# A change to a kernel

A Trainium2 kernel in raw Bass. Each change is traced through the code before it is run; then its result is given, and at the end why.

## The inputs

From the reference program:

~~~python
D_MODEL = 1024
BATCH = 1
SEQ = 256
DEPTH = 2
GRID_W = 64
CTX_LEN = 256
ROPE_THETA = 10000.0
NORM_EPS = 1e-6
SUBLN_EPS = 1e-5
LN_EPS = 1e-5
Q_BLOCK = 128
A_GROUPS = 8
A_WIDTH = D_MODEL // 2
A_GROUP_DIM = A_WIDTH // A_GROUPS
A_CHUNK = 128
B_HEADS = 4
B_HEAD_DIM = 64
B_V_DIM = 2 * B_HEAD_DIM
B_WIDTH = B_HEADS * B_V_DIM
B_QK = B_HEADS * 2 * B_HEAD_DIM
EVEN_IN = 3 * A_WIDTH + 2 * B_QK + 2 * B_WIDTH
EVEN_MIX = A_WIDTH + B_WIDTH
EVEN_SPLITS = (A_WIDTH, 2 * A_WIDTH, 3 * A_WIDTH, 3 * A_WIDTH + B_QK,
               3 * A_WIDTH + 2 * B_QK, 3 * A_WIDTH + 2 * B_QK + B_WIDTH)
C_HEADS = 8
C_NOPE = 128
C_ROPE = 64
C_V = 128
C_Q_RANK = 256
C_KV_RANK = 128
C_WIDTH = C_HEADS * C_V
ODD_IN = C_Q_RANK + C_KV_RANK + C_ROPE + C_WIDTH
ODD_SPLITS = (C_Q_RANK, C_Q_RANK + C_KV_RANK, C_Q_RANK + C_KV_RANK + C_ROPE)
N_EVEN = (DEPTH + 1) // 2
N_ODD = DEPTH // 2
F32 = jnp.float32
HEAD_DIM = 64
HEADS_A = 8
HEADS_B = 8
HEADS_C = 8
WIDTH = HEADS_A * HEAD_DIM
def setup_inputs(seed=0):
    out = dict(first_inputs(seed))
    for name, value in second_inputs(seed + 1).items():
        if name != "x":
            out[name + "_2"] = value
    return out
def setup_inputs(seed=0):
    import zlib
    import numpy as np
    out = dict(_drawn_inputs(seed))
    spreads = {}
    factors = {'norm_w': 8.0,
     'ada_b': 5.768,
     'a_bs': 8.0,
     'a_ln_w': 8.0,
     'a_ln_b': 8.0,
     'b_lq1': 8.0,
     'b_lk1': 4.053,
     'b_lq2': 189.136,
     'b_lk2': 8.0,
     'b_subln_w': 8.0,
     'c_q_norm_w': 8.0,
     'c_wq_b': 2.697,
     'c_kv_norm_w': 8.0,
     'final_w': 2.702,
     'norm_gain_2': 4.118,
     'forget_bias_2': 2.866}
    for name, (base, spread) in spreads.items():
        noise = np.random.default_rng([zlib.crc32(name.encode()), seed]).standard_normal(out[name].shape)
        drawn = base * np.exp(spread * noise) if base else spread * noise
        out[name] = __import__('jax').numpy.asarray(drawn.astype(out[name].dtype))
    for name, factor in factors.items():
        out[name] = (out[name] * factor).astype(out[name].dtype)
    return out
~~~

## The kernel

This version passes the check below. Parts that the changes do not touch are left out, as marked.

~~~python
from contextlib import ExitStack
import numpy as np
import concourse.bass as bass
import concourse.mybir as mybir
F32 = mybir.dt.float32
F32R = mybir.dt.float32r
I32 = mybir.dt.int32
ALU = mybir.AluOpType
ACT = mybir.ActivationFunctionType
AX_X = mybir.AxisListType.X
P = 128
D = 1024
KT = D // P
SEQ = 256
TOK = 512
LAT, CTX = slice(0, SEQ), slice(SEQ, TOK)
NORMED, EARLY = (LAT, CTX), (CTX, LAT)
# ... lines 18 to 28 left out
HEADS, HEAD_DIM, WIDTH = 8, 64, 512
IDX0 = 12 * WIDTH
MISC0 = IDX0 + 512
N_FEW = 8 + 8
N_SMALL = 64 + N_FEW
# ... lines 34 to 43 left out
K_AXC, K_AXS, K_PRC, K_PRS, K_ID, K_MASK, K_CUM, K_END = 0, 256, 512, 768, 1024, 1152, 1408, 1664
# ... lines 45 to 95 left out
    last = {"av": "act", "au": "act", "bv": "act", "bq": "act", "bk": "act", "az": "dve", "bz": "dve", "eout": "dve",
            "ckv": "act", "kr": "act", "cq": "act", "cz": "dve", "oout": "dve",
            "qi": "act", "q": "act", "k": "act", "g": "dve", "out": "dve"}
# ... lines 99 to 121 left out
ADA_COLS = 256
ADA_FIRST, ADA_ALL, NADA_RAW = 8, 24, 4
# ... lines 124 to 240 left out
TB, NT2 = len(TR1), len(TR2)
# ... lines 242 to 245 left out
assert NT2 % 2 == 0 and len(TR1_OF) == TB and len(TR2_OF) == NT2
assert L1_PAIR[L1_IN - 1] == NPAIR1 - 1
def weight_source(t, name, i, layer=None):
# ... lines 249 to 278 left out
    if name == "misc":
        return cols(w, MISC0, N_SMALL)
# ... lines 281 to 298 left out
def build_program(nc, t, out):
    with ExitStack() as ctx:
        def sb(name, shape, dt=F32):
            return ctx.enter_context(nc.sbuf_tensor(name, shape, dt))
        def ps(name, shape):
            return ctx.enter_context(nc.psum_tensor(name, shape, F32))
        def sem(name):
            return ctx.enter_context(nc.semaphore(name))
        with nc.sbuf_tensor("ada_raw", [P, NADA_RAW, KT, ADA_COLS], F32) as ada_raw, \
# ... lines 308 to 314 stand in the diff
        w_hi, w_lo = sb("w_hi", [P, NSPLIT, WEL], F32R), sb("w_lo", [P, NSPLIT, WEL], F32R)
        work = sb("work", [P, 12288])
        const = sb("const", [P, K_END])
        ones = sb("ones", [P, P])
        vec = sb("vec", [P, V_END])
        mod = sb("mod", [P, 2, NADA, 2])
        amod = sb("amod", [P, 2, 2, KT])
        cond = sb("cond", [P, KT, 2])
        pick2 = sb("pick2", [P, 2])
# ... lines 324 to 330 stand in the diff
        shuf, cosx = terms2[:, 0, :], terms2[:, 1, :]
        ntmp = sb("ntmp", [P, 4, SEQ])
        rs_v = ntmp[:, 0:2, :].rearrange("p a n -> p (a n)")
        rs_t = terms2[:, :, :].rearrange("p a n -> p (a n)")
        rs = sb("rs", [P, TOK])
        col = sb("col", [P, 4, 4])
        gain2_0 = sb("gain2_0", [P, KT])
        small = sb("small", [P, 64])
        lamt = tanh[:, 0, 0:4 * B_HEAD_DIM].rearrange("p (j d) -> p j d", j=4)
        lnst = sb("lnst", [P, 4, 8])
        eps_rms, eps_ln = sb("eps_rms", [P, 1]), sb("eps_ln", [P, 1])
        ident = const[:, K_ID:K_ID + P]
        mask = const[:, K_MASK:K_MASK + SEQ]
        cum = const[:, K_CUM:K_CUM + SEQ]
# ... lines 345 to 355 left out
        ws_raw = prob[:, :, :].rearrange("p a (g q) -> p (a g) q", q=P)
# ... lines 357 to 363 left out
        mix_o = [w[:, 0:C_HEADS * SEQ].rearrange("p (h n) -> p h n", h=C_HEADS) for w in (m_hi, m_lo)]
        ckv_o, cq_o = expd[:, 0, :], expd[:, 1, :].rearrange("p (k n) -> p k n", k=2)
        kvn_hi, kvn_lo = m_hi[:, 2048:2560], m_lo[:, 2048:2560]
        cqn_hi = m_hi[:, 2560:3072].rearrange("p (k n) -> p k n", k=2)
        cqn_lo = m_lo[:, 2560:3072].rearrange("p (k n) -> p k n", k=2)
# ... lines 369 to 381 left out
        decay_rest = work[:, 11648:11904]
        wf = work[:, 11904:11936].rearrange("p (i c) -> p i c", i=2)
        lf = work[:, 11936:11952].rearrange("p (i c) -> p i c", i=2)
        lfa = work[:, 11952:11968].rearrange("p (i c) -> p i c", i=2)
        top8 = work[:, 12000:12016]
# ... lines 387 to 393 stand in the diff
        fbias = sb("fbias", [P, LAYERS_2, HEADS])
# ... lines 395 to 403 stand in the diff
        landed = [sem(f"landed{i}") for i in range(NRAW)]
        x_in = [sem(f"x_in{n}") for n in range(4)]
        vec_in, ident_in, const_in, ws_in, ln_in, lam_in, misc_in, stored = (
            sem("vec_in"), sem("ident_in"), sem("const_in"), sem("ws_in"), sem("ln_in"), sem("lam_in"),
            sem("misc_in"), sem("stored"))
# ... lines 409 to 411 left out
        ada_in = [[sem(f"ada_in{half}{j}") for j in range(NADA_RAW)] for half in range(2)]
# ... lines 413 to 417 left out
        tr_done, tr_free = sem("tr_done"), sem("tr_free")
# ... lines 419 to 430 left out
        sc_done, max_set, exp_set, prob_set = sem("sc_done"), sem("max_set"), sem("exp_set"), sem("prob_set")
# ... lines 432 to 439 left out
        ctx_bank = [sc[:, 1, 0:SEQ], tr[:, 0, 0:SEQ], tr[:, 1, 0:SEQ]]
        ctx_sums, ctx_rows = ac[:, 2:4], sc[:, 1, CTX]
        q_sums, kv_sums = ac[:, 8:10], ac[:, 16:20]
        q_stat, kv_stat = lnst[:, 0:3, 0:2], lnst[:, 0:3, 4:8]
        misc_hi, misc_lo, misc_mm, misc_set = sem("misc_hi"), sem("misc_lo"), sem("misc_mm"), sem("misc_set")
# ... lines 445 to 454 left out
        block = ctx.enter_context(nc.Block())
        def bank(g):
            return pj[:, g % NBANK, :]
        def layer_gain(lay, k):
            c = V_GAIN2 + KT * lay + k
# ... lines 460 to 467 stand in the diff
            use = TB + lay * NT2 + TR2_OF[("mt", (half, n))]
            tiles = (slice(None), slice(4 * half, 4 * half + 4), token_tile(EARLY[lay], n))
            return use, tr[:, use % 2, :].rearrange("p (m q) -> p m q", m=4), h_hi[tiles], h_lo[tiles]
        def y_bank(i, half):
            return (tr, sc)[half][:, i, :]
# ... lines 473 to 492 left out
        def ada_bank(n):
            if n >= ADA_FIRST:
                return bank(G1_OF[("ada", n)]), bank(G1_OF[("adat", n)])
            place = (sc[:, 1, :], ac[:, :])[n % 2]
# ... lines 497 to 530 left out
        def split_pieces(r):
            name, n = chunk_at(r), flat_len(r)
            src, (hi, lo) = raw[:, r % NRAW, :], split_slot(r)
            if name == "kr":
                twice = src[:, 0:n].rearrange("p (k a m) -> p k a m", k=KT, a=1).broadcast_to([P, KT, 2, C_ROPE])
# ... lines 536 to 549 left out
        def _(sp):
            sp.dma_start(const[:, K_ID:K_ID + P], t["consts"][:, K_ID:K_ID + P]).then_inc(ident_in, 16)
# ... lines 552 to 560 left out
            def load_ada(n):
                if n >= NADA_RAW:
                    sp.wait_ge(*sums_ready(n - NADA_RAW))
                q = ADA_QUANTUM[n]
                c0 = ADA_COLS * (q % 12)
                src = t["ada_w"][q // 12].rearrange("(k p) m -> p k m", p=P)[:, :, c0:c0 + ADA_COLS]
                for half in range(2):
                    tiles = slice(4 * half, 4 * half + 4)
                    sp.dma_start(ada_raw[:, n % NADA_RAW, tiles, :], src[:, tiles, :])\
                        .then_inc(ada_in[half][n % NADA_RAW], 16)
# ... lines 571 to 578 left out
            for r in range(3, RB + LAYERS_2 * C2):
# ... lines 580 to 582 left out
                if r == 6:
                    for a, b in ((0, K_ID), (K_ID + P, K_END)):
                        sp.dma_start(const[:, a:b], t["consts"][:, a:b]).then_inc(const_in, 16)
                    for j, name in enumerate(("b_lq1", "b_lk1", "b_lq2", "b_lk2")):
                        sp.dma_start(lamt[:, j, :], t[name].broadcast_to([P, B_HEAD_DIM])).then_inc(lam_in, 16)
                    for lay in range(LAYERS_2):
                        sp.dma_start(fbias[:, lay, :], t["forget_bias_2"][lay:lay + 1].broadcast_to([P, HEADS]))\
                            .then_inc(lam_in, 16)
                    sp.dma_start(lnw, t["a_ln_w"].broadcast_to([P, A_WIDTH])).then_inc(ln_in, 16)
                    sp.dma_start(lnb, t["a_ln_b"].broadcast_to([P, A_WIDTH])).then_inc(ln_in, 16)
                    by_half = t["a_bs"][0].rearrange("(m e) q -> e m q", e=2)
                    for e in range(2):
                        sp.dma_start(bias_s.rearrange("p (m q) -> p m q", m=4)[64 * e:64 * e + 64],
                                     by_half[e:e + 1].broadcast_to([64, 4, P])).then_inc(ln_in, 16)
# ... lines 597 to 603 left out
        def _(pool):
            pool.memset(cond32[:], 0.0).then_inc(cond_zero, 1)
# ... lines 606 to 608 left out
            pool.wait_ge(tr_done, TB)
            pool.dma_start(misc_raw, weight_source(t, "misc", 0, 0)).then_inc(misc_in, 16)
            for lay in range(1, LAYERS_2):
                pool.wait_ge(misc_lo, lay)
                pool.dma_start(misc_raw, weight_source(t, "misc", 0, lay)).then_inc(misc_in, 16)
        @block.scalar
        def _(act):
# ... lines 616 to 620 left out
            def split_hi(r):
# ... lines 622 to 626 left out
                for src, hi, _ in split_pieces(r):
                    last = nc.scalar.activation(hi, src, ACT.Copy)
# ... lines 629 to 633 left out
            def norm_hi(u, k, cols, shift):
                act.wait_ge(n_tmp, u + 1)
                if shift is None:
                    nc.scalar.activation(h_hi[:, k, cols], ntmp[:, u % 4, :], ACT.Copy).then_inc(n_hi, 1)
                else:
                    nc.scalar.activation(h_hi[:, k, cols], ntmp[:, u % 4, :], ACT.Identity,
                                         bias=shift).then_inc(n_hi, 1)
            def turned(use, dst, src):
                act.wait_ge(tr_done, use + 1)
                nc.scalar.activation(dst, src, ACT.Copy).then_inc(tr_free, 1)
            def early_h_hi(lay, k):
                if k == 0 and lay == 0:
                    act.wait_ge(gain_set, 1)
                nc.scalar.activation(h_hi[:, k, EARLY[lay]], x_t[:, k, LAT], ACT.Copy, scale=layer_gain(lay, k))\
# ... lines 648 to 653 left out
            def ada_evacuate(n):
# ... lines 655 to 658 left out
                nc.scalar.activation(ada_rows[:, n % 2, :], ada_bank(n)[0][:, 0:ADA_COLS], ACT.Copy).then_inc(signal, 1)
# ... lines 660 to 668 left out
            act.wait_ge(tr_free, 1)
# ... lines 670 to 696 left out
            def l0_turned(use):
# ... lines 698 to 711 left out
                else:
# ... lines 713 to 716 left out
                    nc.scalar.activation(expd[:, i % 2, :], src, ACT.Copy, scale=subln).then_inc(tr_free, 1)
            def rope_input(i, dst_scale, src):
                if i >= 2:
                    act.wait_ge(rope_out, i - 1)
                nc.scalar.activation(rope[:, i % 2, :], src, ACT.Copy, scale=dst_scale).then_inc(rope_in, 1)
            def l0_evacuate(c):
# ... lines 723 to 730 left out
                elif kind == "bv":
                    nc.scalar.activation(scr[:, i % 2, :], src, ACT.Copy).then_inc(freed["act"], 1)
                elif kind in ("bq", "bk"):
# ... lines 734 to 737 left out
                    nc.scalar.activation(dst[:, i, CTX], src[:, CTX], ACT.Copy, scale=scale).then_inc(freed["act"], 1)
# ... lines 739 to 753 left out
            def product_hi(i):
                n = MIX_ORDER.index(i)
                act.wait_ge(pr_set, n + 1)
                nc.scalar.activation(m_hi[:, TOK * i:TOK * i + TOK], prod_e[:, n % NMIX, :], ACT.Copy).then_inc(m_hi_set, 1)
            n_turn = TR1_OF[("av", 0)]
            for s in range(L0_IN + L0_DRAIN):
# ... lines 760 to 762 left out
                for u in L0_UNITS.get(s - 2, []):
                    act.wait_ge(pv_done, slot_units(L0_UNITS, u)[-1] + 1)
                    nc.scalar.activation(o_e[:, u // 4, P * (u % 4):P * (u % 4) + P], ac[:, P * (u % 4):P * (u % 4) + P],
                                         ACT.Copy).then_inc(o_set, 1)
# ... lines 767 to 801 left out
            for m in range(KT + 1):
                if m >= 1:
                    cols = slice(0, TOK) if m <= HALVED else LAT
# ... lines 805 to 826 left out
            def l1_turned(use):
                kind, i = TR1[use]
                src = tr[:, use % 2, :]
                act.wait_ge(pv_done, 16 + i // 2)
                turned(use, prob_t[:, i % 2, :], src)
            def l1_evacuate(c):
                for kind, i, engine in chunk_groups(*L1_CHUNKS[c]):
# ... lines 834 to 838 left out
                    if kind == "ckv":
                        act.wait_ge(lat_mm, 1)
                        nc.scalar.activation(scr[:, 0, :], src, ACT.Square).then_inc(lat_sq, 1)
                        nc.scalar.activation(ckv_o, src, ACT.Copy).then_inc(freed["act"], 1)
                    elif kind == "cq":
                        nc.scalar.activation(scr[:, i, 0:SEQ], src[:, 0:SEQ], ACT.Square).then_inc(lat_sq, 1)
                        nc.scalar.activation(cq_o[:, i, :], src[:, 0:SEQ], ACT.Copy).then_inc(freed["act"], 1)
                    elif kind == "kr":
                        rope_input(8, 1.0, src[:, LAT])
                        nc.scalar.activation(kr_o[:, CTX], src[:, CTX], ACT.Copy).then_inc(freed["act"], 1)
# ... lines 849 to 852 left out
                    elif kind == "kn":
                        nc.scalar.activation(kn_o[:, i, :], src, ACT.Copy).then_inc(freed["act"], 1)
                    elif kind == "qn":
                        nc.scalar.activation(qn_o[:, i, :], src[:, 0:SEQ], ACT.Copy, scale=MLA_SCALE).then_inc(freed["act"], 1)
                    elif kind == "qr":
                        j = 9 + i
                        act.wait_ge(rope_out, j - 1)
                        nc.scalar.activation(rope[:, j % 2, :], src[:, 0:SEQ], ACT.Copy, scale=MLA_SCALE)\
                            .then_inc(freed["act"], 1)
            for s in range(L1_IN + L1_DRAIN):
                if 1 <= s < L1_FREE:
                    split_hi(C0 + s + AHEAD)
                while n_turn < TB and TURNS1[n_turn][0] == s - 1 and TR1[n_turn][0] not in PROBS:
# ... lines 866 to 868 left out
                if p is not None:
                    heads, q = slice(p // 2 * 2, p // 2 * 2 + 2), slice(P * (p % 2), P * (p % 2) + P)
                    act.wait_ge(pr_set, 8 + p + 1)
                    nc.scalar.activation(mix_o[0][:, heads, q], prod_o[:, :, q], ACT.Copy).then_inc(m_hi_set, 1)
                if 1 <= s <= L1_IN:
                    l1_evacuate(s - 1)
                if s == LAT_SLOT + 1:
                    act.wait_ge(lat_tmp, 3)
                    nc.scalar.activation(kvn_hi, ntmp[:, 0:2, :].rearrange("p a n -> p (a n)"), ACT.Copy).then_inc(lat_hi, 1)
                if s in L1_NORM:
                    l1_norm_hi(max(KT, L1_NORM[s][0] - 1), L1_NORM[s][1] - 1)
                if s == LAT_SLOT:
                    act.wait_ge(lat_tmp, 2)
                    nc.scalar.activation(cqn_hi, ntmp[:, 2:4, :], ACT.Copy).then_inc(lat_hi, 1)
                if s == L1_IN:
                    split_hi(C0 + s + AHEAD)
                while n_turn < TB and TURNS1[n_turn][0] == s and TR1[n_turn][0] in PROBS:
# ... lines 886 to 897 left out
            for m in range(KT + 1):
                if 1 <= m < KT:
                    split_hi(C0 + L1_IN + m + AHEAD)
                if m >= 1:
# ... lines 902 to 904 left out
                    nc.scalar.activation(scr[:, (m - 1) % 2, SEQ:TOK], x_t[:, m - 1, LAT], ACT.Square,
# ... lines 906 to 908 left out
            for lay in range(LAYERS_2):
                def h_evacuate(c):
                    for kind, i, _ in chunk_groups(*B2_CHUNKS[c]):
# ... lines 912 to 916 left out
                        if kind == "qi":
                            nc.scalar.activation(qi_h[:, i, :], src, ACT.Copy).then_inc(freed["act"], 1)
                        elif kind in ("q", "k"):
                            scale = QK_SCALE if kind == "q" else 1.0
                            if BRANCH_ORDER[i // 4] == FORGET:
                                dst = q_h if kind == "q" else k_h
                                nc.scalar.activation(dst[:, i % NQK, :], src, ACT.Copy, scale=scale).then_inc(freed["act"], 1)
                            else:
                                h_rope_input(rope_free(i), kind == "k", scale, src)
                        elif kind == "v":
# ... lines 927 to 929 left out
                            nc.scalar.activation(v_h[:, n, :], bank(g), ACT.Copy).then_inc(freed["act"], 1)
# ... lines 931 to 943 left out
                def h_rope_input(n, place, scale, src):
                    act.wait_ge(rope_out, ROPES1 + lay * ROPES2 + n)
                    nc.scalar.activation(rope[:, int(place), :], src, ACT.Copy, scale=scale).then_inc(freed["act"], 1)
                def h_turned(use):
                    kind, i = TR2[use]
                    at = TB + lay * NT2 + use
                    src = tr[:, (TB + use) % 2, :]
                    if kind == "misc":
                        turned(at, wf, src[:, 0:2 * N_FEW].rearrange("p (i c) -> p i c", i=2))
                    elif kind == "cf":
                        turned(at, decay_rest[0:N_DECAY, :], src[0:N_DECAY, 0:SEQ])
                    elif kind == "mt":
                        _, tiles, hi, _ = merge_turned(lay, *i)
                        act.wait_ge(tr_done, at + 1)
                        nc.scalar.activation(hi, tiles, ACT.Copy, scale=0.5).then_inc(tr_free, 1)
                    else:
                        if i >= 2:
# ... lines 961 to 970 stand in the diff
                        h_turned(n_turn2)
                        n_turn2 += 1
                    t = PAIR_SLOT.get(s - 3)
                    if t is not None:
                        act.wait_ge(pv2_done, lay * NTRIP + t + 1)
                        nc.scalar.activation(o_h[:, t, :], ac[:, SEQ * (t % 2):SEQ * (t % 2) + SEQ], ACT.Copy).then_inc(o2_set, 1)
                    if s >= 2 and s - 2 < C2 and s <= B2_IN + 1 and B2_CHUNKS[s - 2][0] == "g":
                        i = B2_CHUNKS[s - 2][1]
                        act.wait_ge(og_set, lay * NTRIP + i + 1)
                        nc.scalar.activation(g_hi[:, i, :], ntmp[:, 2 * (i % 2) + 1, :], ACT.Copy).then_inc(g_hi_set, 1)
# ... lines 981 to 1003 left out
                    if t is not None:
                        for u in (2 * t, 2 * t + 1):
                            if u >= 2:
                                act.wait_ge(tr_done, TB + lay * NT2 + TR2_OF[("p", u - 2)] + 1)
# ... lines 1008 to 1013 left out
                        for u in (2 * t, 2 * t + 1):
                            act.wait_ge(recip_set, lay * 24 + u + 1)
                            for i, (a, b) in enumerate(((0, 128), (128, 384))):
                                j = 16 + 2 * (u % 4) + i
                                nc.scalar.activation(expd[:, u % 2, a:b], expd[:, u % 2, a:b], ACT.Copy, scale=small[:, j:j + 1])\
                                    .then_inc(prob2_set, 1)
                for m in range(KT + 1):
                    if 1 <= m < KT:
                        split_hi(pos(B2_IN + m, lay) + AHEAD)
                    if m >= 1:
# ... lines 1024 to 1029 left out
                        if lay == LAYERS_2 - 1:
                            nc.scalar.activation(y_cm[:, m - 1, :], x_t[:, m - 1, LAT], ACT.Copy,
# ... lines 1032 to 1036 left out
            for i in range(2):
                nc.scalar.activation(y_tok[:, i, 512:1024], y_bank(i, 1), ACT.Copy, scale=col[:, 2, i:i + 1]).then_inc(y_act, 1)
# ... lines 1039 to 1041 left out
        def _(dve):
# ... lines 1043 to 1103 left out
            def norm_lo(u, k, cols, shift):
                dve.wait_ge(n_hi, u + 1)
                hi = h_hi[:, k, cols].bitcast(F32)
                if shift is None:
                    nc.vector.tensor_tensor(h_lo[:, k, cols], ntmp[:, u % 4, :], hi, ALU.subtract).then_inc(n_lo, 1)
                else:
                    nc.vector.scalar_tensor_tensor(h_lo[:, k, cols], ntmp[:, u % 4, :], shift, hi, ALU.add,
# ... lines 1111 to 1119 left out
            def rotate_two(src, dst, cos, sin, shuffle):
                dve.wait_ge(rope_out, rotations[0])
                rotations[0] += 1
                cos2, sin2 = (table.rearrange("p (a n) -> p a n", a=1).broadcast_to([P, 2, SEQ]) for table in (cos, sin))
# ... lines 1124 to 1127 left out
            ax_cos, ax_sin = const[:, K_AXC:K_AXC + SEQ], const[:, K_AXS:K_AXS + SEQ]
            pr_cos, pr_sin = const[:, K_PRC:K_PRC + SEQ], const[:, K_PRS:K_PRS + SEQ]
            def early_h_lo(lay, k):
                dve.wait_ge(early_hi, lay * KT + k + 1)
                nc.vector.scalar_tensor_tensor(h_lo[:, k, EARLY[lay]], x_t[:, k, LAT], layer_gain(lay, k),
                                               h_hi[:, k, EARLY[lay]].bitcast(F32), ALU.mult, ALU.subtract).then_inc(early_lo, 1)
            def misc_split_lo(lay):
                dve.wait_ge(misc_hi, lay + 1)
                for src, hi, lo in misc_split:
# ... lines 1137 to 1146 left out
            nc.vector.tensor_scalar(cond32[:, :, 0:2], cond[:], 0.5, None, ALU.mult).then_inc(cond_set, 1)
# ... lines 1148 to 1233 left out
            def head_rsqrt(j):
                dve.wait_ge(tr_free, TR1_OF[("hs", j)] + 1)
# ... lines 1236 to 1241 left out
            def head_end(h):
                dve.wait_ge(tr_free, TR1_OF[("hr", h)] + 1)
                dve.wait_ge(hs_gated, h + 1)
                nc.vector.tensor_tensor(product_place(4 + h), o_e[:, h, :], expd[:, h % 2, :], ALU.mult).then_inc(pr_set, 1)
            for s in range(L0_IN + L0_DRAIN):
# ... lines 1247 to 1265 left out
                if s == LN_STAT:
                    dve.wait_ge(tr_free, TR1_OF[("av", 3)] + 1)
# ... lines 1268 to 1383 left out
            for s in range(L1_IN + L1_DRAIN):
# ... lines 1385 to 1410 left out
                if p is not None:
                    heads, q = slice(p // 2 * 2, p // 2 * 2 + 2), slice(P * (p % 2), P * (p % 2) + P)
# ... lines 1413 to 1427 left out
                if p is not None:
                    heads, q = slice(p // 2 * 2, p // 2 * 2 + 2), slice(P * (p % 2), P * (p % 2) + P)
                    dve.wait_ge(pv_done, 16 + p + 1)
                    nc.vector.scalar_tensor_tensor(
                        prod_o[:, :, q], ac[:, SEQ * (p % 2):SEQ * (p % 2) + SEQ].rearrange("p (e n) -> p e n", e=2), 0.5,
                        x_t[:, heads, SEQ + P * (p % 2):SEQ + P * (p % 2) + P], ALU.mult, ALU.mult).then_inc(pr_set, 1)
                if s in L1_PAIR:
                    for u in (2 * L1_PAIR[s], 2 * L1_PAIR[s] + 1):
# ... lines 1436 to 1440 left out
                        nc.vector.tensor_scalar(prob[:, u % 2, :], expd[:, u % 2, :], small[:, 16 + j:17 + j], None, ALU.mult)\
# ... lines 1442 to 1448 left out
            for m in range(KT + 1):
# ... lines 1450 to 1454 left out
                if m >= 2:
                    add_square(2, m - 2, TOK)
# ... lines 1457 to 1462 left out
            add_square(2, KT - 1, TOK)
            two_norms_rsqrt(2, 2)
            tile_cols = ((0, 128), (128, 384))
            for lay in range(LAYERS_2):
                masks = (mask[:, P:SEQ], mask)
                def h_evacuate(c):
                    for kind, i, _ in chunk_groups(*B2_CHUNKS[c]):
                        g = G2_OF[(kind, i)]
                        if kind == "k" and BRANCH_ORDER[i // 4] != FORGET:
                            dve.wait_ge(*freed_at(g, lay))
                            rotate_two(rope[:, :, :], qk_h[:, i % NQK, :, :], pr_cos, pr_sin, PR_SHUFFLE)
# ... lines 1474 to 1536 left out
                factor = slice(0, SEQ) if lay else slice(SEQ, TOK)
# ... lines 1538 to 1547 left out
                for s in range(B2_IN + B2_DRAIN):
# ... lines 1549 to 1553 left out
                    if s == 1:
                        h_norm(1, 3)
                    if s == 2:
                        h_norm(3, 6)
                    if s == 3:
                        h_norm(6, KT + 1)
# ... lines 1560 to 1566 stand in the diff
                        i = 2 * QI_SLOT[s]
                        dve.wait_ge(*freed_at(G2_OF[("qi", i + 1)], lay))
                        rotate_two(qi_h[:, i:i + 2, :], qi_h[:, i:i + 2, :], pr_cos, pr_sin, PR_SHUFFLE)
                    if lay == 0 and s in X_SLOT:
                        k = X_SLOT[s]
                        dve.wait_ge(x_set, 1)
# ... lines 1573 to 1579 left out
                    if s - 1 in MERGE_TURN:
                        for n in range(2):
                            use, tiles, hi, lo = merge_turned(lay, MERGE_TURN[s - 1], n)
                            dve.wait_ge(tr_free, use + 1)
# ... lines 1584 to 1596 left out
                    if s == FEW_SLOT:
                        dve.wait_ge(tr_free, TB + lay * NT2 + TR2_OF[("misc", 0)] + 1)
# ... lines 1599 to 1616 left out
                    if s == DECAY_SLOT + 1:
                        dve.wait_ge(tr_free, TB + lay * NT2 + TR2_OF[("cf", 0)] + 1)
# ... lines 1619 to 1656 left out
        def _(pe):
            def turn_bank(use):
                if use >= 2:
                    pe.wait_ge(tr_free, use - 1)
            def products(dst, term, first, final):
                lh, ll, rh, rl = term
                nc.tensor.matmul(dst, lh, rh, start=first, stop=False)
                nc.tensor.matmul(dst, lh, rl, start=False, stop=False)
                return nc.tensor.matmul(dst, ll, rh, start=False, stop=final)
            def chunk_terms(kind, i, c, lay):
                wh, wl = split_views(pos(c, lay))
                kt = wh.shape[1]
                if kind in ("av", "au", "bv", "bq", "bk", "az", "bz", "ckv", "kr"):
                    return [(wh[:, k, :], wl[:, k, :], h_hi[:, k, :], h_lo[:, k, :]) for k in range(kt)], TOK
                if kind in ("cq", "cz"):
                    return [(wh[:, k, :], wl[:, k, :], h_hi[:, k, LAT], h_lo[:, k, LAT]) for k in range(kt)], SEQ
                if kind in ("q", "k", "g"):
                    return [(wh[:, k, :], wl[:, k, :], h_hi[:, k, NORMED[lay]], h_lo[:, k, NORMED[lay]]) for k in range(kt)], SEQ
                if kind == "eout":
                    return [(wh[:, k, :], wl[:, k, :], m_hi[:, TOK * k:TOK * k + TOK], m_lo[:, TOK * k:TOK * k + TOK])
                            for k in range(kt)], TOK
                if kind == "oout":
                    return [(wh[:, k, :], wl[:, k, :], m_hi[:, SEQ * k:SEQ * k + SEQ], m_lo[:, SEQ * k:SEQ * k + SEQ])
                            for k in range(kt)], SEQ
                if kind == "kn":
                    a = slice(P * (i % 4), P * (i % 4) + P)
                    return [(wh[:, 0, a], wl[:, 0, a], kvn_hi, kvn_lo)], TOK
                if kind == "vm":
                    a = slice(P * i[1], P * i[1] + P)
                    return [(kvn_hi[:, a], kvn_lo[:, a], wh[:, 0, TOK:2 * TOK], wl[:, 0, TOK:2 * TOK])], TOK
                if kind == "qn":
                    a = slice(P * (i % 2), P * (i % 2) + P)
                    return [(wh[:, k, a], wl[:, k, a], cqn_hi[:, k, :], cqn_lo[:, k, :]) for k in range(kt)], SEQ
                if kind == "qr":
                    a = slice(2 * P, 3 * P)
                    return [(wh[:, k, a], wl[:, k, a], cqn_hi[:, k, :], cqn_lo[:, k, :]) for k in range(kt)], SEQ
                return [(wh[:, k, :], wl[:, k, :], h_hi[:, k, EARLY[lay]], h_lo[:, k, EARLY[lay]]) for k in range(kt)], SEQ
            def project(c, lay=None, part=(0.0, 1.0), moving=None, order=range(KT)):
# ... lines 1695 to 1698 left out
                for kind, i, _ in chunk_groups(*chunks[c]):
                    g = of[(kind, i)]
                    terms, n = chunk_terms(kind, i, c, lay)
                    kt = len(terms)
# ... lines 1703 to 1705 left out
                    for n_k in range(k0, k1):
                        k = order[n_k]
                        if moving is not None:
                            pe.wait_ge(moving[0], moving[1](k))
                        last = products(bank(g)[:, 0:n], terms[k], n_k == 0, n_k == kt - 1)
                    if k1 == kt:
                        last.then_inc(proj_done, 1)
            def project_tokens(c, lay):
# ... lines 1714 to 1720 left out
                for n in range(2):
# ... lines 1722 to 1724 left out
                    for e in range(2):
# ... lines 1726 to 1728 left out
                        else:
                            tok = token_tile(NORMED[lay], n)
                            rows = h_hi[:, k, tok], h_lo[:, k, tok]
                        last = products(bank(g), (*rows, wh[:, e, :], wl[:, e, :]), k == 0, k == kt - 1)
# ... lines 1733 to 1736 left out
            def condition(n):
# ... lines 1738 to 1742 left out
                for half in range(2):
                    pe.wait_ge(ada_in[half][n % NADA_RAW], 16 * (n // NADA_RAW + 1))
                    for c in range(4):
                        last = nc.tensor.matmul(sums[32 * c:32 * c + 32, 0:ADA_COLS], cond32[:, 4 * half + c, :],
# ... lines 1747 to 1774 left out
            nc.tensor.transpose(tr[:, 0, 0:V_END], vec_rows[0:V_END, :], const[0:V_END, K_ID:K_ID + V_END]).then_inc(tr_done, 1)
# ... lines 1776 to 1828 left out
            def l0_values(u):
                h, i = u // 4, u % 4
                tiles = range(4) if i < 2 else range(2, 4)
                pe.wait_ge(tr_free, TR1_OF[("p", u)] + 1)
# ... lines 1833 to 1856 left out
            for s in range(L0_IN + L0_DRAIN):
                units = L0_UNITS.get(s, [])
                if s in (MIX_SLOT, MIX_SLOT + 1):
                    if s == MIX_SLOT:
                        pe.wait_ge(ln_set, 4)
                        pe.wait_ge(tr_free, TR1_OF[("ws", 1)] + 1)
# ... lines 1863 to 1913 left out
            for m, part in ((0, (0.0, early)), (1, (0.0, early)), (0, (early, 1.0)), (1, (early, 1.0))):
                project(L0_IN + m, part=part, moving=ready, order=MIX_ORDER)
            for m in range(2, HALVED):
                project(L0_IN + m, order=MIX_ORDER)
            def half_project(m, cols, dst):
                wh, wl = split_views(pos(L0_IN + m, None))
                for n, k in enumerate(MIX_ORDER):
                    a = slice(TOK * k + cols.start, TOK * k + cols.stop)
                    last = products(dst, (wh[:, k, :], wl[:, k, :], m_hi[:, a], m_lo[:, a]), n == 0, n == KT - 1)
# ... lines 1923 to 1928 left out
            pe.wait_ge(tr_free, TR1_OF[("p1", 0)])
# ... lines 1930 to 1941 left out
            def l1_scores(p):
                hp, q = p // 2, slice(P * (p % 2), P * (p % 2) + P)
# ... lines 1944 to 1950 left out
                for e in range(2):
                    rows = slice(64 * e, 64 * e + 64)
                    last = nc.tensor.matmul(sc[:, e, :], qr_o[rows, hp, q], kr_o[rows, :], start=False, stop=True)
                last.then_inc(sc_done, 1)
            def l1_values(p):
                pe.wait_ge(tr_free, TR1_OF[("p1", 2 * p + 1)] + 1)
# ... lines 1957 to 1959 left out
                for e in range(2):
                    h, c0 = p // 2 * 2 + e, SEQ * (p % 2) + P * e
                    for n in range(4):
                        last = nc.tensor.matmul(ac[:, c0:c0 + P], v_o[:, n, P * h:P * h + P], prob_t[:, e, P * n:P * n + P],
                                                start=(n == 0), stop=(n == 3))
                last.then_inc(pv_done, 1)
            def l1_turn(p):
                for u in (2 * p, 2 * p + 1):
                    turn_probs(TR1_OF[("p1", u)], (prob_set, 16 + u + 1), prob[:, u % 2, :], TOK)
            def latent_spread(dst, stat, nt, value):
                pe.wait_ge(lat_col, value)
                for i in range(nt):
                    last = nc.tensor.matmul(dst[:, P * i:P * i + P], stat[:, 2, i:i + 1].broadcast_to([P, P]), ident,
                                            start=True, stop=True)
                last.then_inc(lat_rs, 1)
            def out_part(tiles, a, b):
                for m in tiles:
                    project(C0 + L1_IN + m, part=(a / KT, b / KT), moving=(m_lo_set, lambda k: 8 + k // 2 * 2 + 2))
            for s in range(L1_IN):
# ... lines 1979 to 1982 left out
                if s < L1_IN:
# ... lines 1984 to 1991 left out
                    if s == 0:
                        for k in range(KT):
                            for c in range(2):
                                project(C0 + c, moving=(n_lo, lambda j: 2 * KT + j + 1), part=(k / KT, (k + 1) / KT))
# ... lines 1996 to 2014 left out
                    elif s == 3:
                        project(C0 + s, part=(0.0, 0.75))
                        pe.wait_ge(ctx_col, 1)
                        for i in range(2):
                            last = nc.tensor.matmul(ctx_rows[:, P * i:P * i + P], col[:, 2, 2 + i:3 + i].broadcast_to([P, P]),
# ... lines 2020 to 2022 left out
                    elif s >= 2:
                        project(C0 + s, moving=ready)
# ... lines 2025 to 2042 left out
            for lay in range(LAYERS_2):
                def turn2_bank(use):
                    if use >= 2:
                        pe.wait_ge(tr_free, TB + lay * NT2 + use - 1)
                    return tr[:, (TB + use) % 2, :]
                HALVES = (slice(0, 64), slice(64, 128))
                def index_scores(m):
                    pe.wait_ge(rope_out, ROPES1 + lay * ROPES2 + ROPE_ORDER.index(("qi", m // 2)) + 1)
                    pe.wait_ge(neg_set, lay * 48 + 4 * (m + 1))
                    for e, rows in enumerate(HALVES):
                        nc.tensor.matmul(sc[:, e, 0:128], qi_h[rows, m, 0:P], ki_h[rows, 0:P], start=True, stop=True)
                    for e, rows in enumerate(HALVES):
                        last = nc.tensor.matmul(sc[:, e, 128:384], qi_h[rows, m, P:SEQ], ki_h[rows, :], start=True, stop=True)
                    last.then_inc(is_done, 1)
                def pair_scores(pair):
# ... lines 2058 to 2072 left out
                    if forget:
                        for e in range(2):
                            head = 2 * (pair % 4) + e
                            one = pick[0:N_DECAY, head:head + 1].broadcast_to([N_DECAY, P])
# ... lines 2077 to 2079 left out
                def pair_values(pair):
                    pe.wait_ge(tr_free, TB + lay * NT2 + TR2_OF[("p", 2 * pair + 1)] + 1)
# ... lines 2082 to 2084 left out
                        pe.wait_ge(o2_set, lay * NTRIP + pair)
                    c0, v = SEQ * (pair % 2), v_h[:, :, P * (pair % 4):P * (pair % 4) + P]
                    for e, rows in enumerate(HALVES):
                        nc.tensor.matmul(ac[rows, c0:c0 + SEQ], v[:, 0, rows], prob_t[:, e, 0:SEQ], start=True, stop=False)
                    for e, rows in enumerate(HALVES):
                        last = nc.tensor.matmul(ac[rows, c0 + P:c0 + SEQ], v[:, 1, rows], prob_t[:, e, SEQ:384],
# ... lines 2091 to 2109 stand in the diff
                    use = TR2_OF[("mt", (half, n))]
                    bank_t = turn2_bank(use)
                    if half:
                        pe.wait_ge(mg_lo, lay * 4 + n + 1)
                    pe.wait_ge(mg_set, lay * 4 + 2 * half + n + 1)
                    for m in range(4):
                        last = nc.tensor.transpose(bank_t[:, P * m:P * m + P], acc_h[:, n, P * m:P * m + P], ident)
                    last.then_inc(tr_done, 1)
                for s in range(B2_IN):
# ... lines 2119 to 2125 left out
                    ready = None
                    if (kind, i) == ("q", 0):
                        ready = (n_lo, lambda k: 4 * KT + lay * KT + k + 1)
                    if kind in ("v", "merge", "branch"):
                        project_tokens(s, lay)
                    else:
# ... lines 2132 to 2141 stand in the diff
                        pe.wait_ge(lf_set, lay + 1)
                        nc.tensor.matmul(bank_t[0:N_DECAY, 0:SEQ], lf_rows[:, 0, :], cum[:, 0:SEQ], start=True, stop=False)
                        nc.tensor.matmul(bank_t[0:N_DECAY, P:SEQ], lf_rows[:, 1, :], cum[:, 0:P], start=False, stop=True)\
                            .then_inc(tr_done, 1)
                    if s - 1 in PAIR_SLOT:
                        for v in (2 * PAIR_SLOT[s - 1], 2 * PAIR_SLOT[s - 1] + 1):
# ... lines 2148 to 2157 left out
                def turn_output(k):
                    pe.wait_ge(y_gain, k + 1)
                    if k == 0:
                        pe.wait_ge(tr_free, TB + LAYERS_2 * NT2)
# ... lines 2162 to 2167 left out
                project(B2_IN, lay, part=(0.0, 0.5), moving=merged)
# ... lines 2169 to 2172 left out
                project(B2_IN, lay, part=(0.5, 1.0), moving=merged)
# ... lines 2174 to 2206 left out
~~~

## The check

Each version is built for the chip and then run in the instruction-level simulator with its race detector on. The run must end, and the outputs must be finite and agree with the reference within bounds. A version can fail by a data race, a semaphore race, a deadlock, NaN or inf, wrong values, a read of memory that it has not written, or a refusal by the build. The simulator fills memory that was never written with NaN and refuses most reads of bytes that still belong to an earlier tile.

## Change 1, to the kernel above

~~~diff
--- before.py
+++ after.py
@@ -308,7 +308,7 @@
                 nc.sbuf_tensor("cond32", [P, KT, 32], F32) as cond32:
             pass
         m_hi, m_lo = sb("m_hi", [P, KT * TOK], F32R), sb("m_lo", [P, KT * TOK], F32R)
-        few_parts = [sb("few_hi", [P, KT, N_FEW], F32R), sb("few_lo", [P, KT, N_FEW], F32R)]
+        prob = sb("prob", [P, 2, TOK])
         x_t = sb("x_t", [P, KT, TOK])
         h_hi, h_lo = sb("h_hi", [P, KT, TOK], F32R), sb("h_lo", [P, KT, TOK], F32R)
         raw = sb("raw", [P, NRAW, WEL])
@@ -324,7 +324,6 @@
         scr = sb("scr", [P, 2, TOK])
         tanh = sb("tanh", [P, 2, TOK])
         expd = sb("expd", [P, 2, TOK])
-        prob = sb("prob", [P, 2, TOK])
         prob_t = sb("prob_t", [P, 2, TOK])
         rope = sb("rope", [P, 2, SEQ])
         terms2 = sb("terms2", [P, 2, SEQ])
@@ -387,7 +386,8 @@
         vec_rows = scr[:, 0, 0:P]
         relu = tanh[:, :, 0:384]
         ada_rows = tanh[:, 1, :].rearrange("p (a n) -> p a n", a=2)
-        misc_sb = rope[0:N_FEW, 1, :]
+        few_rows = slice(HEAD_DIM, N_SMALL)
+        misc_sb = rope[few_rows, 1, :]
         qi_h, ki_h = x_t[:, 0:4, CTX], x_t[:, 4, CTX]
         g_hi = m_hi[:, 0:NTRIP * SEQ].rearrange("p (t n) -> p t n", t=NTRIP)
         g_lo = m_lo[:, 0:NTRIP * SEQ].rearrange("p (t n) -> p t n", t=NTRIP)
@@ -395,9 +395,8 @@
         pick = sb("pick", [P, HEADS], F32R)
         decays = [h_hi[:, 0, EARLY[lay]] for lay in range(LAYERS_2)]
         misc_raw = prob[:, :, :].rearrange("p a (k m) -> p (a k) m", m=P)[:, :, 0:N_SMALL]
-        key_parts = [w[:, 3072:4096].rearrange("p (k a m) -> p k a m", k=KT, a=2) for w in (m_hi, m_lo)]
-        misc_split = [(misc_raw[:, :, 0:HEAD_DIM].rearrange("p k (a m) -> p k a m", a=1).broadcast_to([P, KT, 2, HEAD_DIM]),
-                       *key_parts), (misc_raw[:, :, HEAD_DIM:N_SMALL], few_parts[0][:], few_parts[1][:])]
+        misc_parts = [w[:, 3072:3072 + KT * N_SMALL].rearrange("p (k m) -> p k m", k=KT) for w in (m_hi, m_lo)]
+        misc_split = [(misc_raw, *misc_parts)]
         y_tok = work[:, 0:2048].rearrange("p (i c) -> p i c", i=2)
         y_cm = work[:, 2048:4096].rearrange("p (k n) -> p k n", k=KT)
         pj, sc, tr, ac = ps("pj", [P, NBANK, 512]), ps("sc", [P, 2, 512]), ps("tr", [P, 2, 512]), ps("ac", [P, 512])
@@ -460,8 +459,6 @@
             return vec[:, c:c + 1] if lay else gain2_0[:, k:k + 1]
         def square_sums(s, nt):
             return sc[:, 1, 0:nt] if s in (2, 3) else ac[:, 0:nt]
-        def few_bank(lay):
-            return tr[0:N_FEW, (TB + lay * NT2 + 1) % 2, 0:SEQ]
         def token_tile(cols, n):
             return slice(cols.start + P * n, cols.start + P * n + P)
         def merge_turned(lay, half, n):
@@ -961,10 +958,11 @@
                             act.wait_ge(pv2_done, lay * NTRIP + i // 2)
                         turned(at, prob_t[:, i % 2, 0:384], src[:, 0:384])
                 split_hi(pos(0, lay) + AHEAD)
-                act.wait_ge(misc_mm, 2 * lay + 2)
-                nc.scalar.activation(ki_h, ac[:, 0:SEQ], ACT.Copy).then_inc(misc_set, 1)
+                act.wait_ge(misc_mm, lay + 1)
                 act.wait_ge(rope_out, ROPES1 + lay * ROPES2)
-                nc.scalar.activation(misc_sb, few_bank(lay), ACT.Copy).then_inc(misc_set, 1)
+                nc.scalar.activation(misc_sb, ac[few_rows, 0:SEQ], ACT.Copy).then_inc(misc_set, 1)
+                nc.scalar.activation(ki_h[0:HEAD_DIM, :], ac[0:HEAD_DIM, 0:SEQ], ACT.Copy)
+                nc.scalar.activation(ki_h[HEAD_DIM:P, :], ac[0:HEAD_DIM, 0:SEQ], ACT.Copy).then_inc(misc_set, 1)
                 n_turn2 = 0
                 for s in range(B2_IN + B2_DRAIN):
                     while n_turn2 < NT2 and TURNS2[n_turn2][0] == s - 1:
@@ -1560,7 +1558,7 @@
                         if lay == 0:
                             nc.vector.tensor_scalar(rs[:, 0:SEQ], sc[:, 0, 0:SEQ], 1.0, None, ALU.mult).then_inc(x_set, 1)
                     if s == KI_SLOT:
-                        dve.wait_ge(misc_set, 2 * lay + 1)
+                        dve.wait_ge(misc_set, 2 * lay + 2)
                         after(nc.vector.tensor_tensor(ki_h, ki_h, sc[:, 0, factor], ALU.mult))
                         rotate(ki_h, ki_h, pr_cos, pr_sin, PR_SHUFFLE)
                     if s in QI_SLOT:
@@ -2091,19 +2089,12 @@
                                                 start=False, stop=True)
                     last.then_inc(pv2_done, 1)
                 pe.wait_ge(misc_lo, lay + 1)
-                key_hi, key_lo = (w[:, 3072:4096].rearrange("p (k m) -> p k m", k=KT) for w in (m_hi, m_lo))
-                few_hi, few_lo = few_parts
-                moving = [(h_hi[:, k, EARLY[lay]], h_lo[:, k, EARLY[lay]]) for k in range(KT)]
-                terms = [(key_hi[:, k, :], key_lo[:, k, :], *moving[k]) for k in range(KT)]
-                few = [(few_hi[:, k, :], few_lo[:, k, :], *moving[k]) for k in range(KT)]
+                small_hi, small_lo = misc_parts
+                terms = [(small_hi[:, k, :], small_lo[:, k, :], h_hi[:, k, EARLY[lay]], h_lo[:, k, EARLY[lay]])
+                         for k in range(KT)]
                 for k in range(KT):
                     pe.wait_ge(early_lo, lay * KT + k + 1)
-                    last = products(ac[:, 0:SEQ], terms[k], k == 0, k == KT - 1)
-                    if k == KT - 1:
-                        last.then_inc(misc_mm, 1)
-                    if k == 0:
-                        pe.wait_ge(tr_free, TB + lay * NT2)
-                    last = products(few_bank(lay), few[k], k == 0, k == KT - 1)
+                    last = products(ac[0:N_SMALL, 0:SEQ], terms[k], k == 0, k == KT - 1)
                 last.then_inc(misc_mm, 1)
                 sum_squares(2 + lay, 2 if lay else 4)
                 def turn_merged(half, n):
@@ -2132,10 +2123,11 @@
                         project(s, lay, moving=ready)
                     if s == 0:
                         bank_t = turn2_bank(TR2_OF[("misc", 0)])
-                        pe.wait_ge(misc_set, 2 * lay + 2)
+                        pe.wait_ge(tr_free, TB + lay * NT2)
+                        pe.wait_ge(misc_set, 2 * lay + 1)
                         for i in range(2):
                             last = nc.tensor.transpose(bank_t[:, N_FEW * i:N_FEW * i + N_FEW], misc_sb[:, P * i:P * i + P],
-                                                       const[0:N_FEW, K_ID:K_ID + N_FEW])
+                                                       const[few_rows, K_ID + HEAD_DIM:K_ID + N_SMALL])
                         last.then_inc(tr_done, 1)
                     if s == DECAY_SLOT:
                         bank_t = turn2_bank(TR2_OF[("cf", 0)])
~~~

### Trace

1. Hunks in order.
- Allocation: `few_parts` (2 × 8·16·4 = 1024 B per partition) goes. `prob` (2·512·4 = 4096 B) moves from after `expd` to right after `m_lo`.
- `misc_sb` moves from `rope[0:16, 1]` to `rope[64:80, 1]`.
- `key_parts` with duplicated keys becomes `misc_parts`, `m_hi/m_lo[:, 3072:3712]`, eight tiles of 80 columns.
- `few_bank` in `tr` goes.
- ACT: one wait on `misc_mm`, then the copy of rows 64:80, then two key copies into `ki_h`. `misc_set` still rises by 2 per layer.
- DVE: the key wait becomes `2*lay+2`.
- PE: one product group into `ac[0:80, 0:256]`, one `misc_mm` increment per layer. The `tr_free` wait moves to s == 0, and the transpose operands start at partition 64.

2. Matmul shapes. `N_SMALL` = 64+16 = 80. For k = 0 the stationary operand is `small_hi[:, 0, :]`, [128, 80], and the moving one is [128, 256]. The output is [80, 256] fp32, 1 KiB of a 2 KiB bank. k = 0 starts the group, k = 3 accumulates, and k = 7 stops it and increments. The Trainium skill's PSUM page says `first_mm` clears the bank's `has_written` bits, not its data, over the quadrants written, here partitions 0-95. Only rows 0:80 are read. Later `pair_values` groups have their own `start=True` matmuls.

3. Do the new halves overlap live data? `g_hi` takes `m_hi[:, 0:NTRIP*SEQ]`; the key region already began at 3072, and 3072+640 = 3712 is inside the former 3072:4096. The source `misc_raw` is [P, 8, 80], the same shape as each part. The printed lo loop iterates over `misc_split`, now with one entry; its body is left out. Nothing new is covered there.

4. `misc_mm` counts. Layer 0: PE gives 1, ACT waits 1. Layer 1: PE gives 2, ACT waits 2. Formerly it was 2 and 4. No other printed wait names this semaphore. ACT writes layer 1's halves from its own stream; the exact place is left out.

5. `misc_set` counts. Layer 0: `misc_sb` gives 1, the second key copy gives 2. PE at s == 0 needs 1 and reads only `misc_sb`; DVE at `KI_SLOT` needs 2. Layer 1: 3 and 4, waited as 3 and 4. The first key copy has no increment, but it precedes the second on ACT, whose queue is strict FIFO, and `split_hi` likewise increments only on its last piece. Both halves of `ki_h` are therefore behind value 2.

6. Can PE overwrite `ac` while ACT still copies the key, since PE now waits only for 1? `sum_squares(2 + lay, ...)` uses `sc[:, 1]`, since s is 2 or 3. `index_scores` writes `sc`. The next printed write to `ac` is `pair_values`, which first waits `tr_free` for that pair's `("p", 2*pair+1)`. That increment comes from `h_turned`, which ACT issues after both key copies. The bank is not reused too soon.

7. Does the earlier `rope_out` wait block ACT? `ROPES1 + lay * ROPES2` counts only rotations of earlier layers, none of which needs this layer's key. The key rotation waits for `misc_set` and is numbered later. No cycle forms.

8. Banks of `tr`. The removed few product carried `tr_free >= TB + lay*NT2`. The same wait now stands before the misc transposes at s == 0. If misc is turn 0, it writes `tr[:, TB % 2]` with all earlier turns freed, and turn 1 follows it. Other `tr` writes between the two places do not show; lines 2119 to 2125 are left out. The printed lines keep the order.

9. Operands. Each transpose input is [16, 128] at partition 64. The identity is `const[64:80, K_ID+64:K_ID+80]`, the diagonal block of `ident`, also at partition 64. The output [128, 16] at columns 0 and 16 is what ACT turns into `wf`. The copy `ki_h[64:128] <- ac[0:64]` moves 64 lanes from quadrant 0 to quadrant 2. The VectorE page's hold model tracks input and output start quadrants separately; for ACT the Trainium skill does not say more. The starts are 0 and 64, for 64 partitions each, and no printed constraint is broken.

10. `misc_sb` and `rope`. Rows 64:80 of `rope[:, 1, :]` are protected as rows 0:16 were: the write follows the old rotations. A later `h_rope_input` overwrites the full row set. Its first write's order against the misc turn depends on the partly hidden schedule, but the wait names and the buffer half are those of the previous version, and full-height writes hit either row range.

11. What lies under `prob` now? `ada_raw` is 4·8·256·4 = 32768 B, then `cond32` 8·32·4 = 1024 B, both released by `pass`. `m_hi` and `m_lo` take 2·16384 = 32768 B. `prob` therefore starts exactly on `cond32` and covers it with `prob[:, 0, 0:256]`; its other 3072 B lie beyond. `few_parts` formerly covered exactly those 1024 B and was written only near the second program.

12. Who writes `prob` before `cond32` is dead? `condition(n)` reads `cond32` as the stationary operand, for 24 quanta, the last 16 in layer-0 projection banks. The earliest writer of `prob` is the load through `ws_raw`, which fills all 1024 columns; later come layer 0's probabilities. The `ws_raw` load, its wait and the slots of the last quanta are left out. `MIX_SLOT` needs `("ws", 1)` turned. Products into `m_hi` already require every `ada_raw` read to be over, which bounds the last quantum but not the earlier load. This is an open exposure: no printed line shows the race and none closes it.

13. Would leaving `prob` put something else on `cond32`? `x_t` would start at 32768 and be loaded at the head, so placing a 4096 B buffer there keeps `x_t` clear of `ada_raw` and `cond32`. The total shrinks by 1024 B, so space is no issue.

14. Weighing. The arithmetic, counts, `ac` lifetime and transpose operands all hold. The riskiest new access is a write of `prob` over `cond32`; its ordering sits in unseen lines, and if it were missing it would show as a data race. Among the new accesses with printed orders, the riskiest is the reuse of `ac`, closed by `pe.wait_ge(tr_free, TB + lay * NT2 + TR2_OF[("p", 2 * pair + 1)] + 1)`. With no fault following from the printed lines, the forecast is a pass, with a data race as the main alternative.

Verdict before the run: it passes the check (chance of passing: 59 in 100).

### Result

The version failed with a data race.

~~~text
RaceCondition: Single-core race (core 0)
WRITE(prob) without proper synchronization with prior op READ(cond32) which is PE instruction #134, but this WRITE is only synchronized with PE instructions through #111. The current op is SDMA packets on HWDGE queue of SP (qSPDynamicHW) engines 0,1,2,3,4,5,6,7,8,9,10,11,12,13,14,15 (#44 on engine 0).
Prior Instruction I-6369 :  PE Matmult wait:S[ada_in02]>=32 out=[dt.float32@sc_set+512:[[1024, 32], [1, 256]]] in=[dt.float32@ada_raw_set+4096:[[8192, 128], [1, 256]], dt.float32@cond32_set:[[256, 128], [1, 32]]] start_tensor_calc=True stop_tensor_calc=False tile_size=(128, 32) tile_position=(0, 0) 
Current Instruction I-105 :  SP DMACopy out=[dt.float32@prob_set:[[1024, 128], [128, 8], [1, 128]]] in=[dt.float32@in_a_ws_dram_set:[[128, 128], [16384, 8], [1, 128]]] queue=qSPDynamicHW mode=Copy oob_is_err=True cce_op=AluOpType.bypass single_packet=False ant_dge_precooked=True  update:S[ws_in]+=16
~~~

## Trying a fix

Step 12 found it: the SP load signalling `ws_in` writes `prob` over `cond32`, read by PE #134 after `ada_in02`>=32; the write is synchronized only through PE #111. Moving `prob` caused it. An unused 1024 B buffer there also protects against later `prob` writers.

~~~diff
--- before.py
+++ after.py
@@ -309,4 +309,5 @@
             pass
         m_hi, m_lo = sb("m_hi", [P, KT * TOK], F32R), sb("m_lo", [P, KT * TOK], F32R)
+        cond_hold = sb("cond_hold", [P, KT, 32])
         prob = sb("prob", [P, 2, TOK])
         x_t = sb("x_t", [P, KT, TOK])
~~~

`cond_hold` takes the 8·32·4 = 1024 B of `cond32` and is never written, so `prob` and `x_t` start beyond both temporary buffers. The total returns to that of the passing kernel, and no semaphore count changes. What remains is a second fault behind this early one, most likely in the partition-64 misc path or the reuse of `ac`; the traced waits there hold, so a pass is likely. Chance of passing: 86 in 100.

The patched version passed the check.

The run confirms that 1024 B kept clear after `m_lo` cure the fault; the patched version was not run on a chip. No order is added, and both the merged product group and the early place of `prob` stay. Given up are the 1024 B that dropping `few_parts` had freed. `prob` could also return after `expd`, with the held bytes left before `x_t`. Nothing was tested apart from the other hunks.

## Why change 1 failed

The deciding rule comes from the message and the code: a write to reused bytes must be ordered after their last read. In the passing kernel `few_hi` and `few_lo`, 512 B each, filled those bytes. They took only the misc split, whose source is loaded after `pool.wait_ge(tr_done, TB)`.

A chip would likely be harmed (not run). By the Trainium skill's overview page, engines synchronize only through semaphores, so the load can replace conditioning values still to be read, corrupting the modulation sums.

The trace in hindsight. Steps 11 and 12 found the exact bytes, the writer and the reader. The error was the weighing: step 12 said "no printed line shows the race and none closes it", and step 14 still ranked a pass first.

The printed code argued against that. Before the change `prob` shared nothing with `cond32`, so its load needed no wait for the conditioning matmuls, and no hunk adds one. The SP waits in `load_ada`, `sp.wait_ge(*sums_ready(n - NADA_RAW))`, name at most quantum 19 of the quanta 0 to 23, so by their names they would not cover the last four even for a load issued after all of them. The body of `sums_ready` and the other SP waits are left out.

Step 12 also stated that products into `m_hi` bound the last quantum; no printed line was quoted for that, and it does not bear on the earlier load. It also claims too much: `m_hi` is 16384 B and lies over slots 0 and 1 of `ada_raw` only, while quanta 22 and 23 use slots 2 and 3, under `m_lo`. Step 4 says that ACT writes layer 1's halves, but ACT writes only the high half; the low half is written on DVE, in `misc_split_lo`. Step 14's "no fault following from the printed lines" leaves out the other half of step 12, that none closes the race, and so treats an order nobody had shown as one that holds. The byte sums of steps 11 and 13 hold, and the patched version relies on them: it keeps the 1024 B free and starts `prob` behind them.

To carry over. When a change moves a buffer onto storage released by an earlier one, find its first writer, a DMA through a view included, and any other writer not ordered after that one, and require for each an order behind the last access to the old buffer; a wait that was not needed before the move should not be presumed to exist.
